# A change to a kernel

A Trainium2 kernel in Tile for eight cores. Each change is traced through the code before it is run; then its result is given, and at the end why.

## The inputs

From the reference program:

~~~python
D_MODEL = 1024
BATCH = 1
SEQ = 1024
DEPTH = 1
GRID_W = 64
D_MIX = D_MODEL
GDN_WIDTH = D_MIX // 2
NA_WIDTH = D_MIX - GDN_WIDTH
GDN_HEAD_DIM = 128
GDN_HEADS = GDN_WIDTH // GDN_HEAD_DIM
NA_HEAD_DIM = 64
NA_HEADS = NA_WIDTH // NA_HEAD_DIM
CONV_WIDTH = 5
GDN_CHUNK = 64
GDN_CONV_CH = 3 * GDN_WIDTH
NA_WIN_R = 8
NA_WIN_C = 16
NA_QBLK_C = 16
NA_KSPAN_C = NA_QBLK_C + NA_WIN_C
D_FF = 4 * D_MODEL
DEEPNORM_ALPHA = (2 * DEPTH) ** 0.25
DEEPNORM_BETA = (8 * DEPTH) ** -0.25
LN_EPS = 1e-5
RMS_EPS = 1e-6
SPLIT_POINTS = (3 * GDN_WIDTH, 4 * GDN_WIDTH, 4 * GDN_WIDTH + 2 * GDN_HEADS, 4 * GDN_WIDTH + 4 * GDN_HEADS)
D_IN = 4 * GDN_WIDTH + 4 * GDN_HEADS + 3 * NA_WIDTH
kernel_name = "hybrid_gdn_natten_deepnorm_encoder"
_first_inputs = setup_float32
_narrow_inputs = setup_float32
~~~

## The kernel

This version passes the check below.

~~~python
import math
from contextlib import ExitStack
import ml_dtypes
import numpy as np
import concourse.bass as bass
from concourse import mybir
from concourse import replica_groups as rgp
F32 = mybir.dt.float32
BF = mybir.dt.bfloat16
ACT = mybir.ActivationFunctionType
ALU = mybir.AluOpType
AX = mybir.AxisListType
PSUM = bass.MemoryType.PSUM
T = 1024
D = 1024
NT = 8
ALPHA = 2 ** 0.25
LN_EPS = 1e-5
RMS_EPS = 1e-6
NEGBIG = -1e30
PAD = 160
RL1 = 2 * PAD + 465
SPANS = (0, 8, 24, 32)
def input_shard_spec():
    return {}
def _na_valid(own_reversed):
    t = np.arange(T)
    act = T - 1 - t if own_reversed else t
    r, c = act // 64, act % 64
    r0 = np.clip(r - 4, 0, 8)
    c0 = np.clip(c - 8, 0, 48)
    rv = (r[None, :] >= r0[:, None]) & (r[None, :] < r0[:, None] + 8)
    cv = (c[None, :] >= c0[:, None]) & (c[None, :] < c0[:, None] + 16)
    return rv & cv
def _na_masks():
    out = np.zeros((2, 128, 3, 384), np.float32)
    for d in range(2):
        v = _na_valid(bool(d))
        for ti, j in enumerate((0, 1, 3)):
            q = np.arange(8)[:, None] * 64 + 16 * j + np.arange(16)[None, :]
            k = np.arange(12)[:, None] * 64 + SPANS[j] + np.arange(32)[None, :]
            m = v[q.reshape(-1)][:, k.reshape(-1)]
            assert (m.sum(1) == 128).all()
            out[d, :, ti, :] = np.where(m, 0.0, NEGBIG)[::-1]
    return out.reshape(2, 128, 3 * 384)
NROW = 50
def _consts():
    i = np.arange(128)
    eye = np.eye(128)
    perm = np.stack([eye, eye[::-1]])
    lv = np.zeros((128, 7, 128))
    for n in range(7):
        b = 1 << n
        s, c = i[:, None], i[None, :]
        lv[:, n, :] = -1.0 * ((s // (2 * b) == c // (2 * b)) & ((s // b) % 2 == 0) & ((c // b) % 2 == 1))
    neg = np.where(i[None, :] < i[:, None], -30000.0, 0.0)
    nw = np.zeros((128, 256))
    nw[:64, :128] = 1.0 / 64
    nw[64:, :128] = RMS_EPS / 64
    nw[64:, 128:] = 1.0 / 64
    nw[:64, 128:] = RMS_EPS / 64
    tri = (i[:, None] <= i[None, :]).astype(np.float32)
    sl = (i[:, None] > i[None, :]).astype(np.float32)
    cb = np.concatenate([eye, np.ones((128, 128)), tri, sl, neg, eye[::-1], nw, np.full((128, 128), 1.0 / 128),
                         lv.reshape(128, 896)], axis=1)
    cf = np.concatenate([tri, sl, np.ones((128, 128)), eye[::-1]], axis=1)
    rp = np.zeros((2, 15, 15))
    for d in range(2):
        for r in range(15):
            rp[d, r, (r // 5) * 5 + 4 - r % 5 if d == 1 else r] = 1.0
    bf = ml_dtypes.bfloat16
    return cb.astype(bf), cf.astype(np.float32), perm.astype(bf), rp.astype(bf)
def kernel(tc, ins, outs):
    with ExitStack() as st:
        _body(tc, ins, outs, st)
def _body(tc, ins, outs, st):
    nc = tc.nc
    pe, act, dve, pool, sp = nc.tensor, nc.scalar, nc.vector, nc.gpsimd, nc.sync
    GROUPS = [list(range(8))]
    cb, cf, perm, rp = _consts()
    h_cb = nc.inline_tensor(cb, name="k_cb")
    h_cf = nc.inline_tensor(cf, name="k_cf")
    h_perm = nc.inline_tensor(perm, name="k_perm")
    h_rp = nc.inline_tensor(rp, name="k_rp")
    h_mask = nc.inline_tensor(_na_masks().astype(ml_dtypes.bfloat16), name="k_mask")
    NCB = cb.shape[1]
    ET = mybir.EngineType
    pre0 = act.preload_act_table_set("natural_log_exp_and_others")
    pid = nc.partition_id()
    dr = pid // 4
    hd = pid % 4
    def pl(name, side, bufs=1, stack=None, **kw):
        return (stack or st).enter_context(tc.tile_pool(name=name, bufs=bufs, side=side, **kw))
    ps = st.enter_context(tc.tile_pool(name="ps", bufs=1, space=PSUM))
    P1 = pl("persist", "left")
    WB = pl("wbuf", "left", bufs=3)
    projst, mixst, lnst = ExitStack(), ExitStack(), ExitStack()
    EA = pl("early", "left", stack=projst)
    MB = pl("mixb", "right", stack=mixst)
    LN = pl("lnin", "right", stack=lnst)
    TAGS = {"A": 2, "G": 4, "N": 1, "O": 1}
    def bank(name, dt=F32, tag="A"):
        return ps.tile([128, 512 if dt == F32 else 1024], dt, name=name, tag=tag, bufs=TAGS[tag])
    def v3(ap, c=128):
        return ap.rearrange("p (a c) -> p a c", c=c)
    def v2(ap):
        return ap.rearrange("p a c -> p (a c)")
    def bc(ap, n=128):
        return ap.unsqueeze(2).to_broadcast([128, ap.shape[1], n])
    x = ins["x"][0]
    w_in = ins["w_in"][0]
    cbt = P1.tile([128, NCB], BF, name="cbt")
    eye, ones_b, tri_b, sl_b, neg, flip = [cbt[:, 128 * i:128 * i + 128] for i in range(6)]
    nwt = cbt[:, 768:1024]
    mean_b = cbt[:, 1024:1152]
    lvm = cbt[:, 1152:2048]
    cft = P1.tile([128, 512], F32, name="cft")
    tri, sl, ones_f, flip_f = [cft[:, 128 * i:128 * i + 128] for i in range(4)]
    pm = P1.tile([128, 128], BF, name="pm")
    rowsA = P1.tile([16, 128], BF, name="rowsA")
    rowsC = P1.tile([15, 128], BF, name="rowsC")
    rows = P1.tile([NROW, 128], BF, name="rows")
    perm_rows = P1.tile([15, 15], BF, name="perm_rows")
    al2 = P1.tile([128, 16], BF, name="al2")
    WQ, WK, WV, WNQ, WNK, WNV, WAB = [128 * i for i in range(7)]
    wraw = EA.tile([128, 8, 784], BF, name="wraw")
    spq = [None]
    in_manual = [False]
    def after(ins, other):
        tc.add_manual_dep(ins.ins, other.ins.name, mybir.DependencyInfo(mybir.DependencyClass.Sync, mybir.DependencyReason.DATA), reason="order of loads")
    def spd(out, in_):
        if spq[0] is None or in_manual[0]:
            spq[0] = sp.dma_start(out=out, in_=in_)
        else:
            with tc.issue_after(spq[0].ins):
                spq[0] = sp.dma_start(out=out, in_=in_)
        return spq[0]
    def wcol(dst, off, width=128):
        spd(wraw[:, :, dst:dst + width], w_in[:, bass.ds(off, width)].rearrange("(k p) f -> p k f", p=128))
    wz = EA.tile([128, 8, 512], BF, name="wz")
    xt = [LN.tile([128, D], BF, name=f"xt{i}") for i in range(6)]
    rps = LN.tile([1, 4 * RL1], BF, name="rps")
    bias = MB.tile([128, 6, 384], BF, name="bias")
    bmask = EA.tile([128, 3, 384], BF, name="bmask")
    strip = nc.dram_tensor("rp_strip", [2 * RL1], BF)
    dj = nc.dram_tensor("rp_cols", [2, 3, 16, 19, 32], BF)
    Zt = [[MB.tile([128, 4, 128], BF, name=f"Z{n}_{h}") for h in range(2)] for n in range(1, 7)]
    wlt = [[MB.tile([128, 4, 128], BF, name=f"wl{n}_{h}") for h in range(2)] for n in range(1, 7)]
    eye4 = eye.unsqueeze(1).to_broadcast([128, 4, 128])
    def const(name, v):
        t = P1.tile([128, 1], F32, name=name)
        dve.memset(t[:], v)
        return t
    def x_load(i):
        spd(xt[i][:], x[bass.ds(dr * ((7 - 2 * i) * 128) + i * 128, 128), :])
    def early_loads():
        act.dma_start(out=cbt[:, 0:1152], in_=h_cb[:, 0:1152])
        act.dma_start(out=rowsA[0:8, :], in_=ins["ln_in_g"].rearrange("(k p) -> k p", p=128))
        act.dma_start(out=rowsA[8:16, :], in_=ins["ln_in_b"].rearrange("(k p) -> k p", p=128))
        act.dma_start(out=al2[:, 0:8], in_=ins["a_log"].rearrange("a b c -> (a b c)").partition_broadcast(128))
        act.dma_start(out=al2[:, 8:16], in_=ins["dt_bias"].rearrange("a b c -> (a b c)").partition_broadcast(128))
        x_load(0)
        spd(pm[:], h_perm[bass.ds(dr, 1)].rearrange("a p f -> (a p) f"))
        x_load(1)
        x_load(2)
        x_load(3)
        x_load(4)
        spd(wraw[:, :, WAB:WAB + 16], w_in[:, 2048:2064].rearrange("(k p) f -> p k f", p=128))
        x_load(5)
        wcol(WK, hd * 128 + 512)
        wcol(WV, hd * 128 + 1024)
        wcol(WQ, hd * 128)
        spd(cft[:], h_cf[:, :])
        spd(cbt[:, 1152:NCB], h_cb[:, 1152:NCB])
        spd(v2(bmask[:]), h_mask[bass.ds(dr, 1)].rearrange("a p f -> (a p) f"))
        wcol(WNK, hd * 128 + 2576)
        wcol(WNQ, hd * 128 + 2064)
        wcol(WNV, hd * 128 + 3088)
        spd(wz[:], w_in[:, 1536:2048].rearrange("(k p) f -> p k f", p=128))
    def vec_dmas():
        for s in (1, 2, 0):
            pool.dma_start(out=rowsC[5 * s:5 * s + 5, :], in_=ins["conv_w"][0, :, bass.ds(hd * 128 + s * 512, 128)])
        pool.dma_start(out=perm_rows[:], in_=h_rp[bass.ds(dr, 1)].rearrange("a p f -> (a p) f"))
        src = ins["rpb"].rearrange("l h r c -> l h (r c)")[0, bass.ds(hd * 2, 2), :]
        pool.dma_start(out=v3(rps[:], RL1)[:, 0:2, PAD:PAD + 465], in_=src.unsqueeze(0))
        pool.dma_start(out=rows[0:1, :], in_=ins["gdn_norm_g"][:, :])
    def vec_dmas2():
        pool.dma_start(out=rows[1:33, :], in_=ins["b1"][0].rearrange("(k p) -> k p", p=128))
        pool.dma_start(out=rows[33:34, 0:64], in_=ins["na_norm_g"][:, :])
        pool.dma_start(out=rows[33:34, 64:128], in_=ins["na_norm_g"][:, :])
        pool.dma_start(out=rows[34:42, :], in_=ins["ln1_g"][0].rearrange("(k p) -> k p", p=128))
        pool.dma_start(out=rows[42:50, :], in_=ins["ln1_b"][0].rearrange("(k p) -> k p", p=128))
    def flip_rpb():
        r4 = v3(rps[:], RL1)
        pool.tensor_copy(out=r4[:, 2:4, PAD:PAD + 465], in_=r4[:, 0:2, PAD:PAD + 465][:, :, ::-1])
        spd(strip[:].unsqueeze(0), rps[0:1, bass.ds(dr * 2 * RL1, 2 * RL1)])
    def dj_dmas():
        a0 = strip[:]
        for h in range(2):
            for ti, sh in enumerate((0, 8, 16)):
                spd(dj[h, ti], bass.AP(a0.tensor, h * RL1 + PAD - sh, [[1, 16], [31, 19], [1, 32]]))
    bias_last = []
    def bias_dmas():
        dj0 = dj[:]
        for h in range(2):
            for ti in range(3):
                bias_last.append(spd(bias[:, h * 3 + ti, :], bass.AP(dj0.tensor, (h * 3 + ti) * 16 * 608, [[32, 8], [608, 16], [1, 384]])))
    def part(ap, n, odd):
        return ap.rearrange("p i (m two b) -> p i m two b", two=2, b=1 << n)[:, :, :, odd, :]
    def zinit():
        for n in range(1, 7):
            for h in range(2):
                pool.tensor_copy(out=part(Zt[n - 1][h][:], n, 1), in_=part(eye4, n, 1))
    def wlinit():
        for n in range(1, 7):
            for h in range(2):
                pool.memset(part(wlt[n - 1][h][:], n, 0), 0.0)
    cols = P1.tile([128, 65], F32, name="cols")
    colsb = P1.tile([128, 15], BF, name="colsb")
    cols1a = P1.tile([128, 16], F32, name="cols1a")
    dg = EA.tile([128, 15, 128], BF, name="dg")
    def taps():
        pcols = bank("pcols", tag="N")
        pe.matmul(pcols[:, 0:15], lhsT=rowsC[:], rhs=perm_rows[:], start=True, stop=True)
        dve.tensor_copy(out=colsb[:], in_=pcols[:, 0:15])
        for s in (1, 2, 0):
            pool.tensor_tensor(out=dg[:, 5 * s:5 * s + 5, :], in0=eye.unsqueeze(1).to_broadcast([128, 5, 128]),
                               in1=colsb[:, 5 * s:5 * s + 5].unsqueeze(2).to_broadcast([128, 5, 128]), op=ALU.mult)
    def other_cols():
        pcols = bank("pcols2", tag="N")
        pe.matmul(pcols[:, 0:NROW], lhsT=rows[:], rhs=eye[0:NROW, 0:NROW], start=True, stop=True)
        dve.tensor_copy(out=cols[:, 15:65], in_=pcols[:, 0:NROW])
        dve.tensor_scalar(out=cols1a[:], in0=cols[:, 49:65], scalar1=ALPHA, scalar2=None, op0=ALU.mult)
    colsA = P1.tile([128, 16], F32, name="colsA")
    xT = EA.tile([128, 8, 768], BF, name="xT")
    mvs, rss, pts = {}, {}, {}
    def ln_stats(i):
        mv = LN.tile([128, 2], F32, name=f"mv{i}")
        bs = LN.tile([128, 2, 6], F32, name=f"bs{i}")
        rs = LN.tile([128, 1], F32, name=f"rs{i}")
        dve.bn_stats(out=bs[:, 0, :], in_=xt[i][:, 0:512])
        dve.bn_stats(out=bs[:, 1, :], in_=xt[i][:, 512:1024])
        dve.bn_aggr(out=mv[:], in_=bs[:])
        if i == 5:
            rv = LN.tile([128, 1], F32, name="rv5")
            dve.tensor_scalar(out=rv[:], in0=mv[:, 1:2], scalar1=LN_EPS, scalar2=None, op0=ALU.add)
            pool.tensor_tensor(out=rs[:], in0=rv[:], in1=mhalf[:], op=ALU.pow)
            mvs[i], rss[i] = mv, rs
            return
        act.activation(out=rs[:], in_=mv[:, 1:2], func=ACT.Ln, bias=epsln[:])
        act.activation(out=rs[:], in_=rs[:], func=ACT.Exp, scale=-0.5)
        mvs[i], rss[i] = mv, rs
    def ln_stats_act(i):
        mv = LN.tile([128, 2], F32, name=f"mv{i}")
        rs = LN.tile([128, 1], F32, name=f"rs{i}")
        jk = LN.tile([128, D], BF, name="jk", tag="jk", bufs=1)
        act.activation(out=jk[:], in_=xt[i][:], func=ACT.Copy, scale=-1.0 / D, accum_out=mv[:, 0:1])
        act.activation(out=jk[:], in_=xt[i][:], func=ACT.Square, bias=mv[:, 0:1], accum_out=mv[:, 1:2])
        act.activation(out=rs[:], in_=mv[:, 1:2], func=ACT.Ln, scale=1.0 / D, bias=epsln[:])
        act.activation(out=rs[:], in_=rs[:], func=ACT.Exp, scale=-0.5)
        mvs[i], rss[i] = mv, rs
        negated.add(i)
    negated = set()
    def ln_apply_a(i):
        xn = LN.tile([128, D], BF, name="xn", tag="xn", bufs=4)
        dve.tensor_scalar(out=xn[:], in0=xt[i][:], scalar1=mvs[i][:, 0:1], scalar2=rss[i][:], op0=ALU.add if i in negated else ALU.subtract, op1=ALU.mult)
        xns[i] = xn
    xns = {}
    def ln_apply(i):
        ln_apply_a(i)
        ln_apply_t(i)
    def ln_apply_t(i):
        xn = xns[i]
        gp, a = i // 4, i % 4
        if a == 0:
            pts[gp] = [bank(f"pt{gp}{m}", BF, tag=tg) for m, tg in enumerate("GGGG" if gp == 0 else "AA")]
        w = 512 if gp == 0 else 256
        per = 2 if gp == 0 else 4
        for k in range(8):
            o = (k % per) * w + a * 128
            pe.transpose(pts[gp][k // per][:, o:o + 128], xn[:, k * 128:(k + 1) * 128], pm[:])
    def ln_evac(gp, k, on_act):
        w = 512 if gp == 0 else 256
        per = 2 if gp == 0 else 4
        src = pts[gp][k // per][:, (k % per) * w:(k % per) * w + w]
        o = xT[:, k, gp * 512:gp * 512 + w]
        if on_act:
            act.activation(out=o, in_=src, func=ACT.Identity, scale=colsA[:, k:k + 1], bias=colsA[:, 8 + k:9 + k])
        else:
            dve.tensor_scalar(out=o, in0=src, scalar1=colsA[:, k:k + 1], scalar2=colsA[:, 8 + k:9 + k], op0=ALU.mult, op1=ALU.add)
    def proj(off, lo, n, tag="A"):
        p = bank("pj", tag=tag)
        for m, k in enumerate((0, 2, 1, 4, 3, 5, 6, 7)):
            pe.matmul(p[:, 0:n], lhsT=wraw[:, k, off:off + 128], rhs=xT[:, k, lo:lo + n], start=(m == 0), stop=(m == 7))
        return p
    hx = [EA.tile([128, 516], BF, name=f"hx{s}") for s in range(3)]
    own = [MB.tile([128, 512], BF, name=f"own{s}") for s in range(3)]
    snd = [MB.tile([128, 512], BF, name=f"snd{s}") for s in range(3)]
    rcv = [MB.tile([128, 512], BF, name=f"rcv{s}") for s in range(3)]
    abx = P1.tile([128, 4, 16], F32, name="abx")
    ext = P1.tile([128, 4, 16], F32, name="ext")
    gbt = P1.tile([128, 4, 16], F32, name="gbt")
    nea = P1.tile([128, 8], F32, name="nea")
    gbo = P1.tile([128, 2, 4], F32, name="gbo")
    absel = P1.tile([128, 4, 2], F32, name="absel")
    absnd = P1.tile([128, 4, 2], F32, name="absnd")
    abrcv = P1.tile([128, 4, 2], F32, name="abrcv")
    SEC = (WQ, WK, WV)
    def ab_prep():
        act.activation(out=nea[:], in_=al2[:, 0:8], func=ACT.Exp)
    def ab_proj():
        p = bank("pab", tag="O")
        for i in range(4):
            for k in range(8):
                pe.matmul(p[:, i * 16:(i + 1) * 16], lhsT=xT[:, k, i * 128:(i + 1) * 128], rhs=wraw[:, k, WAB:WAB + 16], start=(k == 0), stop=(k == 7))
        pab = v3(p[:, 0:64], 16)
        dve.tensor_tensor(out=abx[:, :, 0:8], in0=pab[:, :, 0:8], in1=al2[:, 8:16].unsqueeze(1).to_broadcast([128, 4, 8]), op=ALU.add)
        dve.tensor_scalar(out=ext[:, :, 8:16], in0=pab[:, :, 8:16], scalar1=-1.0, scalar2=80.0, op0=ALU.mult, op1=ALU.min)
        dve.scalar_tensor_tensor(out=ext[:, :, 0:8], in0=abx[:, :, 0:8], scalar=-1.0, in1=abx[:, :, 0:8], op0=ALU.mult, op1=ALU.min)
    def ab_act():
        act.activation(out=ext[:], in_=ext[:], func=ACT.Exp)
        act.activation(out=abx[:, :, 8:16], in_=ext[:, :, 0:8], func=ACT.Ln, bias=1.0)
    def ab_fin():
        dve.tensor_scalar(out=gbt[:, :, 8:16], in0=ext[:, :, 8:16], scalar1=1.0, scalar2=None, op0=ALU.add)
        dve.reciprocal(out=gbt[:, :, 8:16], in_=gbt[:, :, 8:16])
        dve.scalar_tensor_tensor(out=gbt[:, :, 0:8], in0=abx[:, :, 0:8], scalar=0.0, in1=abx[:, :, 8:16], op0=ALU.max, op1=ALU.add)
        dve.scalar_tensor_tensor(out=gbt[:, :, 0:8], in0=gbt[:, :, 0:8], scalar=-1.0, in1=nea[:].unsqueeze(1).to_broadcast([128, 4, 8]), op0=ALU.mult, op1=ALU.mult)
        peer = hd + 4 - dr * 4
        for e in range(2):
            dve.tensor_copy(out=absel[:, :, e:e + 1], in_=gbt[:, :, bass.ds(peer + 8 * e, 1)])
        for e in range(2):
            dve.tensor_copy(out=gbo[:, e, :], in_=gbt[:, :, bass.ds(pid + 8 * e, 1)].rearrange("p a b -> p (a b)"))
    def ab_flip():
        p = bank("pabf", tag="O")
        pe.matmul(p[:, 0:8], lhsT=flip_f, rhs=absel[:].rearrange("p a b -> p (a b)"), start=True, stop=True)
        dve.tensor_copy(out=absnd[:], in_=v3(p[:, 0:8], 2)[:, ::-1, :])
    def section_proj(s):
        p = proj(SEC[s], 0, 512, tag="G")
        if s == 1:
            dve.tensor_copy(out=hx[s][:, 2:514], in_=p[:])
        else:
            act.copy(out=hx[s][:, 2:514], in_=p[:])
    xh2 = EA.tile([128, 8, 2], BF, name="xh2")
    def halo_x():
        for m in range(2):
            o = xh2[:, 4 * m:4 * m + 4, :]
            g_, b_ = [colsA[:, c + 4 * m:c + 4 * m + 4].unsqueeze(2).to_broadcast([128, 4, 2]) for c in (0, 8)]
            t = EA.tile([128, 4, 2], F32, name=f"xh2f{m}")
            dve.tensor_tensor(out=t[:], in0=v3(pts[1][m][:], 256)[:, :, 0:2], in1=g_, op=ALU.mult)
            dve.tensor_tensor(out=o, in0=t[:], in1=b_, op=ALU.add)
    def halos():
        p = bank("phalo", tag="N")
        for s in (1, 2, 0):
            for k in range(8):
                pe.matmul(p[:, 2 * s:2 * s + 2], lhsT=wraw[:, k, SEC[s]:SEC[s] + 128], rhs=xh2[:, k, :], start=(k == 0), stop=(k == 7))
        for s in (1, 2, 0):
            dve.tensor_copy(out=hx[s][:, 514:516], in_=p[:, 2 * s:2 * s + 2])
    silu = {}
    def section_conv(s):
        p = bank("pconv", tag="G")
        for tap in range(5):
            pe.matmul(p[:], lhsT=dg[:, 5 * s + tap, :], rhs=hx[s][:, tap:tap + 512], start=(tap == 0), stop=(tap == 4))
        act.activation(out=own[s][:], in_=p[:], func=ACT.Silu)
        silu[s] = dve.tensor_copy(out=snd[s][:], in_=own[s][:, ::-1])
    GBL = {}
    def sm(name, n=4, dt=F32):
        return P1.tile([128, n], dt, name=name)
    bet, exs, ngc, Es, egs = {}, {}, {}, {}, {}
    gtm = [[MB.tile([128, 4, 128], BF, name=f"gt{h}{m}", tag=f"gt{m}", bufs=1) for m in range(2)] for h in range(2)]
    def gates0(h, g, beta):
        ghb, glo = sm(f"ghb{h}", 4, BF), sm(f"glo{h}")
        first = dve.tensor_copy(out=ghb[:], in_=g)
        dve.tensor_tensor(out=glo[:], in0=g, in1=ghb[:], op=ALU.subtract)
        for i in range(4):
            dve.tensor_scalar(out=gtm[h][0][:, i, :], in0=tri_b, scalar1=g[:, i:i + 1], scalar2=None, op0=ALU.mult)
        for i in range(4):
            dve.tensor_scalar(out=gtm[h][1][:, i, :], in0=tri_b, scalar1=glo[:, i:i + 1], scalar2=None, op0=ALU.mult)
        bet[h] = beta
        return first
    def gates1(h, g):
        pgc = bank("pgc", tag="O")
        pe.matmul(pgc[:, 0:4], lhsT=tri, rhs=g, start=True, stop=True)
        pe.matmul(pgc[:, 4:8], lhsT=sl, rhs=g, start=True, stop=True)
        pe.matmul(pgc[:, 8:12], lhsT=ones_f, rhs=g, start=True, stop=True)
        ex, negc = sm(f"ex{h}", 12), sm(f"negc{h}")
        E_, eg = MB.tile([128, 4, 128], BF, name=f"E{h}"), MB.tile([128, 4, 128], BF, name=f"eg{h}")
        gh, gl = v2(gtm[h][0][:]), v2(gtm[h][1][:])
        p = bank("pdt", tag="G")
        pe.matmul(p[:], lhsT=sl_b, rhs=gh, start=True, stop=False)
        pe.matmul(p[:], lhsT=sl_b, rhs=gl, start=False, stop=False)
        pe.matmul(v3(p[:]), lhsT=eye, rhs=neg.unsqueeze(1).to_broadcast([128, 4, 128]), start=False, stop=True)
        act.activation(out=ex[:], in_=pgc[:, 0:12], func=ACT.Exp)
        act.activation(out=v2(E_[:]), in_=p[:], func=ACT.Exp)
        p = bank("pgb", tag="G")
        pe.matmul(p[:], lhsT=ones_b, rhs=gh, start=True, stop=False)
        pe.matmul(p[:], lhsT=ones_b, rhs=gl, start=False, stop=True)
        last = act.activation(out=v2(eg[:]), in_=p[:], func=ACT.Exp)
        dve.tensor_scalar(out=negc[:], in0=ex[:, 0:4], scalar1=-1.0, scalar2=None, op0=ALU.mult)
        exs[h], ngc[h], Es[h], egs[h] = ex, negc, E_, eg
        return last
    OWN = P1.tile([128, 8, 128], BF, name="OWN")
    xaT = P1.tile([128, 8, 128], BF, name="xaT")
    zs = P1.tile([128, 512], BF, name="zs")
    def own_tokens():
        own_tile = nc.s_assert_within(hd + dr * (3 - hd * 2), 0, 3)
        pool.tensor_copy(out=OWN[:], in_=xT[:].rearrange("p k (a c) -> p k a c", c=128)[:, :, bass.ds(own_tile, 1), :].rearrange("p k a c -> p k (a c)"))
    zc = P1.tile([128, 512], F32, name="zc")
    ze = P1.tile([128, 512], F32, name="ze")
    def gate_mm():
        pz = bank("pz", tag="G")
        for e in range(4):
            for k in range(8):
                pe.matmul(pz[:, e * 128:(e + 1) * 128], lhsT=wz[:, k, e * 128:(e + 1) * 128], rhs=OWN[:, k, :], start=(k == 0), stop=(k == 7))
        act.copy(out=zc[:], in_=pz[:])
        pool.tensor_scalar(out=ze[:], in0=zc[:], scalar1=-80.0, scalar2=None, op0=ALU.max)
    def gate_act(m):
        if m == 0:
            act.activation(out=ze[:], in_=ze[:], func=ACT.Exp, scale=-1.0)
        elif m == 1:
            act.activation(out=ze[:], in_=ze[:], func=ACT.Ln, bias=1.0)
        else:
            act.activation(out=ze[:], in_=ze[:], func=ACT.Exp, scale=-1.0)
    def ch(s, n):
        return own[s][:, n * 128:(n + 1) * 128] if n < 4 else rcv[s][:, (n - 4) * 128:(n - 3) * 128]
    def hs_(s, h):
        return own[s][:] if h == 0 else rcv[s][:]
    ss = P1.tile([128, 16], F32, name="ss")
    bp, kds, rinv = sm("bp", 8), sm("kds", 8), sm("rinv", 8)
    rk = sm("rk", 8)
    sqs = {}
    def sumsq_a(s, h):
        sq = sqs[s, h] = MB.tile([128, 512], BF, name="sq", tag="sq", bufs=2)
        dve.tensor_tensor(out=sq[:], in0=hs_(s, h), in1=hs_(s, h), op=ALU.mult)
    def sumsq_b(s, h, col):
        sq = sqs[s, h]
        p = bank("pss", tag="N")
        for i in range(4):
            pe.matmul(p[:, i:i + 1], lhsT=sq[:, i * 128:(i + 1) * 128], rhs=ones_b[:, 0:1], start=True, stop=True)
        dve.tensor_scalar(out=ss[:, col:col + 4], in0=p[:, 0:4], scalar1=RMS_EPS if s == 1 else 0.0, scalar2=None, op0=ALU.add)
    def sumsq(s, h, col):
        sumsq_a(s, h)
        sumsq_b(s, h, col)
    pkk = {}
    def start_a(h):
        c4 = slice(4 * h, 4 * h + 4)
        dve.reciprocal(out=bp[:, c4], in_=ss[:, c4])
        dve.tensor_tensor(out=bp[:, c4], in0=bp[:, c4], in1=bet[h], op=ALU.mult)
    def start_kk(h):
        p = pkk[h] = bank("pkk", tag="G")
        for i in range(4):
            pe.matmul(p[:, i * 128:(i + 1) * 128], lhsT=ch(1, 4 * h + i), rhs=ch(1, 4 * h + i), start=True, stop=True)
    vT = MB.tile([128, 12, 64], BF, name="vT")
    def na_v():
        p = proj(WNV, 0, 512, tag="G")
        act.copy(out=v2(vT[:, 0:8, :]), in_=p[:])
    epsln = const("epsln", LN_EPS)
    epso = const("epso", 128.0 * RMS_EPS * RMS_EPS)
    mhalf = const("mhalf", -0.5)
    in_manual[0] = True
    reg = ExitStack()
    reg.enter_context(tc.manual_schedule())
    if True:
        early_loads()
        dve.memset(rps[:], 0.0)
        for s in range(3):
            dve.memset(hx[s][:, 0:2], 0.0)
        vec_dmas()
        wlinit()
        zinit()
        pcolA = bank("pcolA", tag="A")
        pe.matmul(pcolA[:, 0:16], lhsT=rowsA[:], rhs=eye[0:16, 0:16], start=True, stop=True)
        dummy = bank("dummy", tag="O")
        def warm(n):
            for _ in range(n):
                pe.matmul(dummy[:], lhsT=eye, rhs=cbt[:, 0:512], start=True, stop=True)
        warm(8)
        ln_stats(0)
        dve.tensor_copy(out=colsA[:], in_=pcolA[:, 0:16])
        ln_stats(1)
        ln_apply(0)
        warm(2)
        ln_stats_act(2)
        ln_stats(3)
        ln_apply(1)
        warm(3)
        ln_stats(4)
        ln_apply(2)
        ln_apply(3)
        flip_rpb()
        taps()
        warm(1)
        ab_prep()
        for k in (0, 1, 4, 5):
            ln_evac(0, k, False)
        for k in (2, 3, 6, 7):
            ln_evac(0, k, True)
        own_tokens()
        vec_dmas2()
        section_proj(1)
        ab_proj()
        ab_act()
        section_proj(2)
        act.preload_act_table_set("silu_and_others")
        ln_apply(4)
        halo_x()
        ab_fin()
        section_proj(0)
        ab_flip()
        halos()
        ln_stats(5)
        section_conv(1)
        gates0(0, gbo[:, 0, :], gbo[:, 1, :])
        section_conv(2)
        sumsq_a(1, 0)
        section_conv(0)
        dj_dmas()
        bias_dmas()
        pre2 = act.preload_act_table_set("natural_log_exp_and_others")
    def peer_of(arm, rank):
        src = rgp.logical_to_physical_core_id(arm.logical)
        dst = rgp.logical_to_physical_core_id(arm.logical - arm.logical % 8 + rank)
        return rgp.CoreAddress.from_physical(dst), rgp.get_dma_mask_from_physical(src, dst)
    with tc.collective(replica_groups=GROUPS, shared_outs=[abrcv[:]] + [r_[:] for r_ in rcv], sems=4, stream="pair", alternate_barrier_sems=True) as cc:
        cnt = None
        for arm in tc.SwitchCoreId([ET.Pool], n=128):
            to, mask = peer_of(arm, arm.logical % 8 ^ 4)
            assert cnt in (None, bin(mask).count("1"))
            cnt = bin(mask).count("1")
            kw = dict(pid=to.pnc, routing_id=to.rid, dma_engine_mask=mask)
            cc.remote_dma(abrcv[:], absnd[:], remote_sem=cc.sems[3], **kw)
            for s in (1, 2, 0):
                cc.remote_dma(rcv[s][:], snd[s][:], remote_sem=cc.sems[s], **kw)
        cc.wait_inc(cc.sems[3], cnt, acquire=[abrcv[:]])
        for s in (1, 2, 0):
            cc.wait_inc(cc.sems[s], cnt, acquire=[rcv[s][:]])
    rcvd = P1.tile([128, 1], BF, name="rcvd")
    wout = P1.tile([128, 8, 1024], BF, name="wout")
    w1v = ins["w1"][0].rearrange("(k p) f -> p k f", p=128)
    w2v = ins["w2"][0].rearrange("(k p) f -> p k f", p=128)
    w1c, w2c = [], []
    def load_w(P, which, c):
        if which == 1:
            t = P.tile([128, 8, 512], BF, name=f"w1c{c}", tag="wc")
            spd(t[:], w1v[:, :, c * 512:(c + 1) * 512])
            w1c.append(t)
        else:
            t = P.tile([128, 4, 1024], BF, name=f"w2c{c}", tag="wc")
            spd(t[:], w2v[:, 4 * c:4 * c + 4, :])
            w2c.append(t)
    gb1 = [abrcv[:, :, e:e + 1].rearrange("p a b -> p (a b)") for e in range(2)]
    gates0(1, gb1[0], gb1[1])
    sumsq_a(1, 1)
    gates1(0, gbo[:, 0, :])
    sumsq_b(1, 0, 0)
    start_kk(0)
    start_a(0)
    gates1(1, gb1[0])
    sumsq_b(1, 1, 4)
    start_kk(1)
    start_a(1)
    gate_mm()
    ln_apply_a(5)
    ln_apply_t(5)
    lnst.close()
    GB = pl("gdn", "right", stack=mixst, reuse_waits="tile")
    def t1k(name, **kw):
        return GB.tile([128, 4, 128], BF, name=name, **kw)
    def lev(n):
        return lvm[:, n * 128:(n + 1) * 128].unsqueeze(1).to_broadcast([128, 4, 128])
    def pp(ap, n):
        return ap.rearrange("p (i m b) -> p i m b", i=4, b=1 << n)
    wt = [t1k(f"wt{h}") for h in range(2)]
    X = [t1k(f"X{h}") for h in range(2)]
    XT = [t1k(f"XT{h}") for h in range(2)]
    kd = [t1k(f"kd{h}") for h in range(2)]
    pq = [t1k(f"pq{h}") for h in range(2)]
    qd = [t1k(f"qd{h}") for h in range(2)]
    igl = [t1k(f"igl{h}") for h in range(2)]
    MT = [t1k(f"MT{h}") for h in range(2)]
    QP = [t1k(f"QP{h}") for h in range(2)]
    r = [GB.tile([128, 4, 256], BF, name=f"r{h}") for h in range(2)]
    uw = [GB.tile([128, 4, 256], BF, name=f"uw{h}") for h in range(2)]
    def start_wt(h):
        p = pkk[h]
        for i in range(4):
            dve.scalar_tensor_tensor(out=wt[h][:, i, :], in0=p[:, i * 128:(i + 1) * 128], scalar=bp[:, 4 * h + i:4 * h + i + 1],
                                     in1=Es[h][:, i, :], op0=ALU.mult, op1=ALU.mult)
        dve.tensor_tensor(out=XT[h][:], in0=wt[h][:], in1=lev(0), op=ALU.mult)
        dve.tensor_tensor(out=XT[h][:], in0=XT[h][:], in1=eye4, op=ALU.add)
        for n in range(1, 7):
            e = dve if n in (1, 2) else pool
            e.tensor_tensor(out=part(wlt[n - 1][h][:], n, 1), in0=part(wt[h][:], n, 1), in1=part(lev(n), n, 1), op=ALU.mult)
    def start_x(h):
        p = bank("pxt", BF, tag="G")
        for i in range(4):
            pe.transpose(p[:, i * 128:(i + 1) * 128], XT[h][:, i, :], eye)
        act.copy(out=X[h][:], in_=v3(p[:, 0:512]))
    def lz(n, h):
        Z = Zt[n - 1][h]
        p = bank("pZ", tag="G")
        pe.matmul(pp(p[:, 0:256], n), lhsT=eye, rhs=part(eye4, n, 0), start=True, stop=False)
        for i in range(4):
            pe.matmul(p[:, i * 64:(i + 1) * 64].rearrange("p (m b) -> p m b", b=1 << n), lhsT=wlt[n - 1][h][:, i, :], rhs=part(X[h][:], n, 0)[:, i], start=False, stop=(i == 3))
        act.copy(out=part(Z[:], n, 0), in_=pp(p[:, 0:256], n))
    def lx(n, h):
        Z = Zt[n - 1][h]
        if n < 6:
            px = bank("pX", tag="G")
            for i in range(4):
                pe.matmul(px[:, i * 64:(i + 1) * 64].rearrange("p (m b) -> p m b", b=1 << n), lhsT=XT[h][:, i, :], rhs=part(Z[:], n, 0)[:, i], start=True, stop=True)
            dve.tensor_copy(out=part(X[h][:], n, 0), in_=pp(px[:, 0:256], n))
        p = bank("pXT", tag="G")
        for i in range(4):
            pe.matmul(p[:, i * 64:(i + 1) * 64].rearrange("p (m b) -> p m b", b=1 << n), lhsT=Z[:, i, :], rhs=part(XT[h][:], n, 1)[:, i], start=True, stop=True)
        act.copy(out=part(XT[h][:], n, 1), in_=pp(p[:, 0:256], n))
    def keys(h):
        c4 = slice(4 * h, 4 * h + 4)
        dve.tensor_tensor(out=kds[:, c4], in0=bp[:, c4], in1=exs[h][:, 4:8], op=ALU.mult)
        act.activation(out=rk[:, c4], in_=ss[:, c4], func=ACT.Ln)
        act.activation(out=rinv[:, c4], in_=rk[:, c4], func=ACT.Exp, scale=0.5)
        p = bank("pkt", BF)
        p2 = bank("pvt", BF)
        for i in range(4):
            pe.transpose(p[:, i * 128:(i + 1) * 128], ch(1, 4 * h + i), eye)
        for i in range(4):
            pe.transpose(p2[:, i * 128:(i + 1) * 128], ch(2, 4 * h + i), eye)
        dve.tensor_tensor(out=r[h][:, :, 128:256], in0=v3(p[:, 0:512]), in1=bc(ngc[h][:]), op=ALU.mult)
        for i in range(4):
            act.activation(out=r[h][:, i, 0:128], in_=p2[:, i * 128:(i + 1) * 128], func=ACT.Copy, scale=rinv[:, 4 * h + i:4 * h + i + 1])
        dve.tensor_tensor(out=kd[h][:], in0=v3(p[:, 0:512]), in1=bc(kds[:, c4]), op=ALU.mult)
    def queries(h):
        p = bank("pkq", tag="G")
        for i in range(4):
            pe.matmul(p[:, i * 128:(i + 1) * 128], lhsT=ch(1, 4 * h + i), rhs=ch(0, 4 * h + i), start=True, stop=True)
        for i in range(4):
            dve.scalar_tensor_tensor(out=pq[h][:, i, :], in0=p[:, i * 128:(i + 1) * 128], scalar=bp[:, 4 * h + i:4 * h + i + 1],
                                     in1=Es[h][:, i, :], op0=ALU.mult, op1=ALU.mult)
        pool.tensor_tensor(out=v2(qd[h][:]), in0=hs_(0, h), in1=v2(egs[h][:]), op=ALU.mult)
        pool.tensor_tensor(out=igl[h][:], in0=eye4, in1=bc(exs[h][:, 8:12]), op=ALU.mult)
    def fin_uw(h):
        for i2 in range(2):
            p = bank("puw", tag="GA"[h])
            for a in range(2):
                i = 2 * i2 + a
                pe.matmul(p[:, a * 256:(a + 1) * 256], lhsT=XT[h][:, i, :], rhs=r[h][:, i, :], start=True, stop=True)
            o = uw[h][:, 2 * i2:2 * i2 + 2, :]
            (act.copy if i2 == 0 else dve.tensor_copy)(out=o, in_=v3(p[:], 256))
    def fin_mq(h):
        p = bank("pM", tag="GA"[h])
        for i in range(4):
            pe.matmul(p[:, i * 128:(i + 1) * 128], lhsT=uw[h][:, i, 128:256], rhs=kd[h][:, i, :], start=True, stop=True)
        dve.tensor_tensor(out=MT[h][:], in0=v3(p[:]), in1=igl[h][:], op=ALU.add)
        p = bank("pQ", tag="GA"[h])
        for i in range(4):
            pe.matmul(p[:, i * 128:(i + 1) * 128], lhsT=uw[h][:, i, 128:256], rhs=pq[h][:, i, :], start=True, stop=True)
        dve.tensor_tensor(out=QP[h][:], in0=v3(p[:]), in1=qd[h][:], op=ALU.add)
    SGW = 132
    cmb = GB.tile([128, 8, SGW + 128], BF, name="cmb")
    sg = cmb[:, :, 0:SGW]
    nas = cmb[:, :, SGW:SGW + 128]
    def slot(n):
        return bass.ds(dr * (7 - 2 * n) + n, 1)
    scan = {"S": None}
    def scan_chunk(n):
        h, i = n // 4, n % 4
        if i == 0:
            scan["b"] = [bank("pSa", tag="G"), bank("pSb", tag="G")], [bank("poa", tag="G"), bank("pob", tag="G")]
        pS, pO = scan["b"]
        c = slice((i // 2) * 128, (i // 2) * 128 + 128)
        pSn, pon = pS[i % 2], pO[i % 2]
        S = scan["S"]
        if n < NT - 1:
            pe.matmul(pSn[:, c], lhsT=kd[h][:, i, :], rhs=uw[h][:, i, 0:128], start=True, stop=(n == 0))
            if n > 0:
                pe.matmul(pSn[:, c], lhsT=MT[h][:, i, :], rhs=S[:], start=False, stop=True)
        pe.matmul(pon[:, c], lhsT=uw[h][:, i, 0:128], rhs=pq[h][:, i, :], start=True, stop=(n == 0))
        if n > 0:
            pe.matmul(pon[:, c], lhsT=S[:], rhs=QP[h][:, i, :], start=False, stop=True)
        if n < NT - 1:
            S = GB.tile([128, 128], BF, name="S", tag="S", bufs=3)
            act.copy(out=S[:], in_=pSn[:, c])
            scan["S"] = S
        o = sg[:, slot(n), 0:128].rearrange("p a c -> p (a c)")
        dve.tensor_copy(out=o if n < 4 else o[:, ::-1], in_=pon[:, c])
    nq = MB.tile([128, 4, 128], BF, name="nq")
    nk = MB.tile([128, 12, 64], BF, name="nk")
    vblk = MB.tile([128, 3, 4, 128], BF, name="vblk")
    vx = MB.tile([128, 12, 256], BF, name="vx")
    ona = GB.tile([128, 512], BF, name="ona")
    onav = v3(ona[:], 64)
    def na_bias():
        for h in range(2):
            for ti in range(3):
                pool.tensor_tensor(out=bias[:, 3 * h + ti, :], in0=bias[:, 3 * h + ti, :], in1=bmask[:, ti, :], op=ALU.add)
    def na_k():
        p = proj(WNK, 0, 512, tag="G")
        act.copy(out=v2(nk[:, 0:8, :]), in_=p[:])
    def na_q():
        p = proj(WNQ, 0, 512)
        act.activation(out=nq[:].rearrange("p j (r c) -> p r j c", c=16), in_=p[:].rearrange("p (r j c) -> p r j c", j=4, c=16), func=ACT.Copy, scale=0.125)
    def na_k2():
        p = proj(WNK, 512, 256)
        act.copy(out=v2(nk[:, 8:12, :]), in_=p[:, 0:256])
    def na_v2():
        p = proj(WNV, 512, 256)
        act.copy(out=v2(vT[:, 8:12, :]), in_=p[:, 0:256])
    def na_vblk():
        for j in range(4):
            pool.tensor_copy(out=vblk[:, :, j, :].rearrange("p b (r c) -> p b r c", c=32),
                            in_=vT[:, :, SPANS[j]:SPANS[j] + 32].rearrange("p (b r) c -> p b r c", r=4))
    def na_vx():
        pool.memset(vx[:, :, 64:192], 1.0)
        for b0, nb in ((0, 8), (8, 4)):
            p = bank("pvx", BF)
            for b in range(nb):
                pe.transpose(p[:, b * 128:(b + 1) * 128], vblk[:, (b0 + b) // 4, (b0 + b) % 4, :], eye)
            pv = v3(p[:, 0:nb * 128])
            cp = act.copy
            cp(out=vx[:, b0:b0 + nb, 0:64], in_=pv[:, :, 0:64])
            cp(out=vx[:, b0:b0 + nb, 192:256], in_=pv[:, :, 64:128])
    po_ = {}
    prs, prts = {}, {}
    def na_sc(s):
        h, j = s // 4, s % 4
        hp = slice(64 * h, 64 * h + 64)
        p = bank("psc", tag="A")
        ti = (0, 1, 1, 2)[j]
        pe.matmul(p[:, 0:384], lhsT=flip, rhs=bias[:, h * 3 + ti, :], start=True, stop=False)
        pe.matmul(p[:, 0:384], lhsT=nq[hp, j, :], rhs=nk[hp, :, SPANS[j]:SPANS[j] + 32], start=False, stop=True)
        nm = GB.tile([128, 1], F32, name="nm", tag="nm", bufs=4)
        dve.tensor_reduce(out=nm[:], in_=p[:, 0:384], axis=AX.X, op=ALU.max, negate=True)
        pr = prs[s] = GB.tile([128, 384], BF, name="pr", tag="pr", bufs=2)
        act.activation(out=pr[:], in_=p[:, 0:384], func=ACT.Exp, bias=nm[:])
    def na_tr(s):
        pr = prs[s]
        pt = bank("ppt", BF, tag="N")
        for b in range(3):
            pe.transpose(pt[:, b * 128:(b + 1) * 128], pr[:, b * 128:(b + 1) * 128], eye)
        prt = prts[s] = GB.tile([128, 384], BF, name="prt", tag="prt", bufs=4)
        dve.tensor_copy(out=prt[:], in_=pt[:, 0:384])
    def na_pv(s):
        h, j = s // 4, s % 4
        if j == 0:
            po_[h] = bank("pno", tag="O")
        po, prt = po_[h], prts[s]
        for b in range(3):
            pe.matmul(po[:, j * 128:(j + 1) * 128], lhsT=vx[:, b * 4 + j, 128 * h:128 * h + 128], rhs=prt[:, b * 128:(b + 1) * 128], start=(b == 0), stop=(b == 2))
    def na_step(s):
        if s < 8:
            na_sc(s)
        if 0 <= s - 1 < 8:
            na_tr(s - 1)
        for d in {2: (0,), 3: (1,), 4: (2,), 5: (3,), 8: (4, 5), 9: (6,), 10: (7,)}.get(s, ()):
            na_pv(d)
    lnn = {}
    def na_norm_a(h, c0, c1):
        po = po_[h]
        sqn = GB.tile([128, 512], BF, name="sqn", tag="sqn", bufs=1)
        act.activation(out=sqn[:, c0:c1], in_=po[:, c0:c1], func=ACT.Square)
        lnn[h, c0] = sqn
    def na_norm_b(h, c0, c1):
        hp = slice(64 * h, 64 * h + 64)
        sqn = lnn[h, c0]
        pn = bank("pns", tag="N")
        pe.matmul(pn[:, c0:c1], lhsT=nwt[:, 128 * h:128 * h + 128], rhs=sqn[:, c0:c1], start=True, stop=True)
        if c0 == 0:
            lnn[h] = GB.tile([128, 512], F32, name="ln_", tag="ln_", bufs=1)
        ln_ = lnn[h]
        act.activation(out=ln_[hp, c0:c1], in_=pn[hp, c0:c1], func=ACT.Ln)
        act.activation(out=ln_[hp, c0:c1], in_=ln_[hp, c0:c1], func=ACT.Exp, scale=-0.5)
    def na_norm_c(h):
        hp = slice(64 * h, 64 * h + 64)
        pv, lv = [t[hp, :].rearrange("p (j r c) -> p r j c", j=4, c=16) for t in (po_[h], lnn[h])]
        for e in range(2):
            o = nas[hp, 0:4, 64 * e:64 * e + 64].rearrange("p a (j c) -> p a j c", c=16)
            dve.tensor_tensor(out=o, in0=pv[:, e::2], in1=lv[:, e::2], op=ALU.mult)
    def na_mirror():
        dve.tensor_copy(out=nas[:, 4:8, :], in_=nas[:, 0:4, :][:, ::-1, :])
    if True:
        start_wt(0)
        start_x(0)
        start_wt(1)
        na_v()
        arrived = dve.tensor_copy(out=rcvd[:], in_=rcv[0][:, 0:1])
        spd(wout[:], ins["w_out"][0].rearrange("(k p) f -> p k f", p=128))
        after(spq[0], arrived)
        for c in range(3):
            load_w(WB, 1, c)
        lz(1, 0)
        start_x(1)
        na_k()
        for k in range(4):
            ln_evac(1, k, False)
            ln_evac(1, 4 + k, True)
        lx(1, 0)
        na_q()
        lz(1, 1)
        sumsq_a(0, 0)
        na_v2()
        lx(1, 1)
        na_vblk()
        lz(2, 0)
        na_k2()
        sumsq_b(0, 0, 8)
        lz(2, 1)
        lx(2, 0)
        keys(0)
        lx(2, 1)
        sumsq_a(0, 1)
        lz(3, 0)
        na_vx()
        sumsq_b(0, 1, 12)
        pool.memset(sg[:, :, 128:SGW], 0.0)
        for n in range(NT):
            pool.tensor_copy(out=sg[:, slot(n), 128:129].rearrange("p a c -> p (a c)"), in_=ss[:, 8 + n:9 + n])
        other_cols()
        na_bias()
    projst.close()
    WB2 = pl("wbuf2", "left", bufs=5, reuse_waits="tile")
    if True:
        for c in range(3, 8):
            load_w(WB2, 1, c)
        lz(3, 1)
        lx(3, 0)
        keys(1)
        lx(3, 1)
        lz(4, 0)
        queries(0)
        na_step(0)
        lz(4, 1)
        lx(4, 0)
        na_step(1)
        lx(4, 1)
        lz(5, 0)
        queries(1)
        na_step(2)
        lz(5, 1)
        lx(5, 0)
        na_step(3)
        lx(5, 1)
        lz(6, 0)
        na_step(4)
        lz(6, 1)
        lx(6, 0)
        fin_uw(0)
        na_step(5)
        lx(6, 1)
        fin_mq(0)
        scan_chunk(0)
        fin_uw(1)
        na_step(6)
        scan_chunk(1)
        fin_mq(1)
        na_norm_a(0, 0, 512)
        na_step(7)
        scan_chunk(2)
        na_norm_b(0, 0, 512)
        scan_chunk(3)
        na_norm_c(0)
        scan_chunk(4)
        na_step(8)
        na_step(9)
        na_step(10)
        scan_chunk(5)
        na_norm_a(1, 0, 512)
        scan_chunk(6)
        na_norm_b(1, 0, 512)
        scan_chunk(7)
        na_norm_c(1)
        na_mirror()
        for g in range(3):
            gate_act(g)
        dve.scalar_tensor_tensor(out=zs[:], in0=zc[:], scalar=cols[:, 15:16], in1=ze[:], op0=ALU.mult, op1=ALU.mult)
    reg.close()
    in_manual[0] = False
    def a2a(dst, src):
        with tc.collective(replica_groups=GROUPS, shared_outs=[dst[:]], sems=1) as cc:
            (recv,) = cc.sems
            inc = cc.remote_dma_broadcast_einops(dst[:], src[:], remote_sem=recv, rearrange="R P S F -> S P R F")
            cc.wait_inc(recv, inc, acquire=[dst[:]])
    rall = P1.tile([128, 8, SGW + 128], BF, name="rall")
    rg = rall[:, :, 0:SGW]
    rna = rall[:, :, SGW:SGW + 128]
    a2a(rall, cmb)
    dve.tensor_scalar(out=xaT[:], in0=OWN[:], scalar1=ALPHA, scalar2=None, op0=ALU.mult)
    ont = P1.tile([128, 4, 128], BF, name="ont")
    osum = P1.tile([128, 512], BF, name="osum")
    dve.tensor_tensor(out=v3(osum[:]), in0=rg[:, 0:4, 0:128], in1=rg[:, 4:8, 0:128], op=ALU.add)
    got = dve.tensor_scalar(out=ont[:], in0=rna[:, bass.ds(dr * 4, 4), :], scalar1=cols[:, 48:49], scalar2=None, op0=ALU.mult)
    mixst.close()
    LB = pl("late", "right", reuse_waits="tile")
    WB3 = pl("wbuf3", "right", bufs=5, reuse_waits="tile")
    g2b = LB.tile([128, D], BF, name="g2b")
    b2b = LB.tile([128, D], BF, name="b2b")
    b2r = LB.tile([1, D], BF, name="b2r")
    for c in range(5):
        load_w(WB3, 2, c)
        if c == 0:
            after(spq[0], got)
    spd(g2b[:], ins["ln2_g"][0].partition_broadcast(128))
    spd(b2b[:], ins["ln2_b"][0].partition_broadcast(128))
    spd(b2r[:], ins["b2"][:, :])
    for c in range(5, 8):
        load_w(WB, 2, c)
    def warm_after(n, ins):
        with tc.issue_after(ins.ins):
            d = bank("warm", tag="A")
            for _ in range(n):
                pe.matmul(d[:], lhsT=eye, rhs=cbt[:, 0:512], start=True, stop=True)
    osq = LB.tile([128, 512], BF, name="osq")
    act.activation(out=osq[:], in_=osum[:], func=ACT.Square)
    ssc = LB.tile([128, 4], BF, name="ssc")
    dve.tensor_scalar(out=ssc[:], in0=rg[:, 0:4, 128:129].rearrange("p a c -> p (a c)"), scalar1=128.0 * RMS_EPS, scalar2=None, op0=ALU.mult)
    p = bank("pos")
    for i in range(4):
        pe.matmul(p[:, i * 128:(i + 1) * 128], lhsT=ssc[:, i:i + 1].to_broadcast([128, 128]), rhs=eye, start=(i == 0), stop=False)
    pe.matmul(p[:], lhsT=mean_b, rhs=osq[:], start=False, stop=True)
    orn = LB.tile([128, 512], BF, name="orn")
    oln = LB.tile([128, 512], F32, name="oln")
    act.activation(out=oln[:], in_=p[:], func=ACT.Ln, bias=epso[:])
    act.activation(out=orn[:], in_=oln[:], func=ACT.Exp, scale=-0.5)
    ozg = LB.tile([128, 512], BF, name="ozg")
    dve.tensor_tensor(out=ozg[:], in0=osum[:], in1=zs[:], op=ALU.mult)
    og = LB.tile([128, 512], BF, name="og")
    dve.tensor_tensor(out=og[:], in0=ozg[:], in1=orn[:], op=ALU.mult)
    pm1 = [bank("pm1a", tag="O"), bank("pm1b", tag="N")]
    for hf in range(2):
        for kk in range(4):
            pe.matmul(pm1[hf][:, kk * 128:(kk + 1) * 128], lhsT=xaT[:, 4 * hf + kk, :], rhs=eye, start=(kk == 0), stop=False)
    for hf in range(2):
        for m in range(4):
            pe.matmul(pm1[hf][:], lhsT=ont[:, m, :], rhs=wout[:, 4 + m, hf * 512:(hf + 1) * 512], start=False, stop=False)
    for hf in range(2):
        for m in range(4):
            pe.matmul(pm1[hf][:], lhsT=og[:, m * 128:(m + 1) * 128], rhs=wout[:, m, hf * 512:(hf + 1) * 512], start=False, stop=(m == 3))
    def norm_stats(banks, nm):
        bs = LB.tile([128, 2, 6], F32, name=f"bs{nm}")
        mv = LB.tile([128, 2], F32, name=f"mv{nm}")
        rs = LB.tile([128, 1], F32, name=f"rs{nm}")
        for hf in range(2):
            dve.bn_stats(out=bs[:, hf, :], in_=banks[hf][:])
        dve.bn_aggr(out=mv[:], in_=bs[:])
        act.activation(out=rs[:], in_=mv[:, 1:2], func=ACT.Ln, bias=epsln[:])
        act.activation(out=rs[:], in_=rs[:], func=ACT.Exp, scale=-0.5)
        return mv, rs
    mv1, rs1 = norm_stats(pm1, "1")
    xh = LB.tile([128, D], BF, name="xh")
    nmr = LB.tile([128, 1], F32, name="nmr")
    dve.tensor_scalar(out=nmr[:], in0=mv1[:, 0:1], scalar1=rs1[:], scalar2=-1.0, op0=ALU.mult, op1=ALU.mult)
    dve.tensor_scalar(out=xh[:, 0:512], in0=pm1[0][:], scalar1=mv1[:, 0:1], scalar2=rs1[:], op0=ALU.subtract, op1=ALU.mult)
    act.activation(out=xh[:, 512:1024], in_=pm1[1][:], func=ACT.Identity, scale=rs1[:], bias=nmr[:])
    x1T = LB.tile([128, 8, 128], BF, name="x1T")
    x1a = LB.tile([128, 8, 128], BF, name="x1a")
    px = [bank("px1", BF), bank("px2", BF)]
    for k in (0, 4, 1, 5, 2, 6, 3, 7):
        pe.transpose(px[k // 4][:, (k % 4) * 128:(k % 4) * 128 + 128], xh[:, k * 128:(k + 1) * 128], pm[:])
    for k in (0, 4, 1, 5, 2, 6, 3, 7):
        src = px[k // 4][:, (k % 4) * 128:(k % 4) * 128 + 128]
        if k >= 4:
            act.activation(out=x1T[:, k, :], in_=src, func=ACT.Identity, scale=cols[:, 49 + k:50 + k], bias=cols[:, 57 + k:58 + k])
        else:
            dve.tensor_scalar(out=x1T[:, k, :], in0=src, scalar1=cols[:, 49 + k:50 + k], scalar2=cols[:, 57 + k:58 + k], op0=ALU.mult, op1=ALU.add)
    dve.tensor_scalar(out=x1a[:], in0=x1T[:], scalar1=ALPHA, scalar2=None, op0=ALU.mult)
    hT = LB.tile([128, 32, 128], BF, name="hT")
    for c in range(8):
        p = bank("pf1", tag="G")
        rl = LB.tile([128, 512], F32, name="rl", tag="rl", bufs=3)
        for f in range(4):
            for k in range(8):
                pe.matmul(p[:, f * 128:(f + 1) * 128], lhsT=w1c[c][:, k, f * 128:(f + 1) * 128], rhs=x1T[:, k, :], start=(k == 0), stop=(k == 7))
        for f in range(4):
            fs = slice(f * 128, (f + 1) * 128)
            act.activation(out=rl[:, fs], in_=p[:, fs], func=ACT.Relu, bias=cols[:, 16 + 4 * c + f:17 + 4 * c + f])
        dve.tensor_tensor(out=hT[:, 4 * c:4 * c + 4, :].rearrange("p a c -> p (a c)"), in0=rl[:], in1=rl[:], op=ALU.mult)
    pm2 = [bank("pm2a", tag="O"), bank("pm2b", tag="N")]
    for hf in range(2):
        pe.matmul(pm2[hf][:], lhsT=ones_b[0:1, :], rhs=b2r[0:1, hf * 512:(hf + 1) * 512], start=True, stop=False)
        for kk in range(4):
            pe.matmul(pm2[hf][:, kk * 128:(kk + 1) * 128], lhsT=x1a[:, 4 * hf + kk, :], rhs=eye, start=False, stop=False)
    for hf in range(2):
        for f in range(32):
            pe.matmul(pm2[hf][:], lhsT=hT[:, f, :], rhs=w2c[f // 4][:, f % 4, hf * 512:(hf + 1) * 512], start=False, stop=(f == 31))
    mv2, rs2 = norm_stats(pm2, "2")
    yt = LB.tile([128, 512], F32, name="yt")
    yb = LB.tile([128, 512], BF, name="yb")
    fin = LB.tile([128, D], BF, name="fin")
    nm2 = LB.tile([128, 1], F32, name="nm2")
    dve.scalar_tensor_tensor(out=yt[:], in0=pm2[0][:], scalar=mv2[:, 0:1], in1=g2b[:, 0:512], op0=ALU.subtract, op1=ALU.mult)
    dve.tensor_scalar(out=nm2[:], in0=mv2[:, 0:1], scalar1=rs2[:], scalar2=-1.0, op0=ALU.mult, op1=ALU.mult)
    act.activation(out=yb[:], in_=pm2[1][:], func=ACT.Identity, scale=rs2[:], bias=nm2[:])
    dve.scalar_tensor_tensor(out=fin[:, 0:512], in0=yt[:], scalar=rs2[:], in1=b2b[:, 0:512], op0=ALU.mult, op1=ALU.add)
    dve.tensor_tensor(out=yb[:], in0=yb[:], in1=g2b[:, 512:1024], op=ALU.mult)
    dve.tensor_tensor(out=fin[:, 512:1024], in0=yb[:], in1=b2b[:, 512:1024], op=ALU.add)
    al = LB.tile([128, 8, D], BF, name="al")
    with tc.If(pid == 0):
        sp.dma_start(out=outs[0][0, 0:128, :], in_=fin[:])
    with tc.collective(replica_groups=GROUPS, shared_outs=[al[:]], sems=4, stream="gather", alternate_barrier_sems=True) as cc:
        cnts = {}
        for arm in tc.SwitchCoreId([ET.Pool], n=128):
            me = arm.logical % 8
            if me == 0:
                cc.wait_entry_barrier(synchronizes=[])
                continue
            to, mask = peer_of(arm, 0)
            assert cnts.setdefault(me, bin(mask).count("1")) == bin(mask).count("1")
            for hf in range(4):
                hs = slice(hf * 256, (hf + 1) * 256)
                cc.remote_dma(al[:, me, hs], fin[:, hs], remote_sem=cc.sems[hf], pid=to.pnc, routing_id=to.rid, dma_engine_mask=mask)
        with tc.If(pid == 0):
            for hf in range(4):
                hs = slice(hf * 256, (hf + 1) * 256)
                cc.wait_inc(cc.sems[hf], sum(cnts.values()), acquire=[al[:, 1:8, hs]])
    with tc.If(pid == 0):
        o = outs[0][0].rearrange("(r p) f -> p r f", p=128)
        for hf in range(4):
            hs = slice(hf * 256, (hf + 1) * 256)
            sp.dma_start(out=o[:, 1:8, hs], in_=al[:, 1:8, hs])
~~~

## The check

Each version is built for the chip and then run in the instruction-level simulator with its race detector on. The run must end, and the outputs must be finite and agree with the reference within bounds. A version can fail by a data race, a semaphore race, a deadlock, NaN or inf, wrong values, a read of memory that it has not written, or a refusal by the build. The simulator fills memory that was never written with NaN and refuses most reads of bytes that still belong to an earlier tile. Tile gives a tile its slot at its first write; tiles of one tag take their slots in the order in which the code first writes them, while other ready work may be reordered; a deadlock over slots is found when the kernel is built. The race detector takes semaphore waits and drains, with what follows from them, as order. Queue order serves between TensorE's matmuls and transposes, except in the row-tile case below; on another engine it does not order a compute instruction's write after an earlier compute instruction's read, whatever the distance. It also counts as data races, when nothing orders them, two engines on one PSUM bank and 32-partition quadrant, reads included; two matmuls from different row tiles of one tiling mode into one bank and quadrant; and two Pool instructions in which different Q7 cores both read or both write the same 16 partitions, the cores being counted from each operand's start partition. A wait on an engine's compute instruction covers its earlier compute instructions. Most reads of SBUF or PSUM bytes last written under another tensor's name are refused, padding included.

## Change 1, to the kernel above

~~~diff
--- before.py
+++ after.py
@@ -848,28 +848,29 @@
         fin_mq(0)
         scan_chunk(0)
         fin_uw(1)
+        na_norm_a(0, 0, 512)
         na_step(6)
         scan_chunk(1)
+        na_norm_b(0, 0, 512)
         fin_mq(1)
-        na_norm_a(0, 0, 512)
         na_step(7)
         scan_chunk(2)
-        na_norm_b(0, 0, 512)
+        na_norm_c(0)
         scan_chunk(3)
-        na_norm_c(0)
+        na_step(8)
         scan_chunk(4)
-        na_step(8)
         na_step(9)
         na_step(10)
+        na_norm_a(1, 0, 512)
         scan_chunk(5)
-        na_norm_a(1, 0, 512)
+        na_norm_b(1, 0, 512)
         scan_chunk(6)
-        na_norm_b(1, 0, 512)
+        na_norm_c(1)
         scan_chunk(7)
-        na_norm_c(1)
         na_mirror()
         for g in range(3):
             gate_act(g)
+        warm(10)
         dve.scalar_tensor_tensor(out=zs[:], in0=zc[:], scalar=cols[:, 15:16], in1=ze[:], op0=ALU.mult, op1=ALU.mult)
     reg.close()
     in_manual[0] = False
~~~

### Trace

1. The hunk, in order.
   - `na_norm_a(0, 0, 512)` moves from after `fin_mq(1)` to before `na_step(6)`. It reads `po_[0]` (PSUM tag "O") and writes `sqn` (SBUF tag, bufs=1).
   - `na_norm_b(0, ...)` moves before `fin_mq(1)`. It touches `pns` (PSUM tag "N", one bank) and `ln_` (bufs=1).
   - `na_norm_c(0)` moves before `scan_chunk(3)`. It reads `po_[0]` and `lnn[0]` and writes `nas`.
   - `na_step(8)` moves before `scan_chunk(4)`.
   - `na_norm_a(1)`, `na_norm_b(1)` and `na_norm_c(1)` each move one scan chunk earlier.
   - `warm(10)` is added after the three `gate_act` calls. It issues ten matmuls into `dummy[:]`, PSUM tag "O".

2. `na_norm_a(0)`: is `po_[0]` complete by then? The table in `na_step` gives `2: (0,), 3: (1,), 4: (2,), 5: (3,)`. So `na_pv(3)`, the last of head 0, is traced in `na_step(5)`, which stands above the moved line. The square reads all 512 written columns. Closed by `5: (3,)`.

3. `na_norm_b(0)`: tag "N" has one slot. The trace order is now `ppt` of `na_tr(5)` in `na_step(6)`, then `pns`, then `ppt` of `na_tr(6)` in `na_step(7)`. The `ppt` is read by `dve.tensor_copy(out=prt[:], ...)` before `pns` is traced. `pns` is last read by `act.activation(out=ln_[hp, c0:c1], in_=pn[hp, c0:c1], ...)` before the next `ppt`. Each tile is finished before its successor, so there is no cycle here.

4. `na_norm_c(0)` against `na_step(8)`: `na_pv(4)` has j == 0 and takes `bank("pno", tag="O")`, the single "O" slot. Does head 0's `pno` still have readers then? Its last reader is `pv[:, e::2]` in `na_norm_c(0)`, which is traced before `scan_chunk(3)`, and `na_step(8)` follows that chunk. That order holds.

5. Head 1: `na_step(10)` holds `na_pv(7)`, and `na_norm_a(1)` comes after it. `sqn`'s earlier reader is the `pns` matmul of `na_norm_b(0)`. `ln_`'s earlier reader is `na_norm_c(0)`. Both come before the second allocation. `prt` has bufs=4: the tile of `na_tr(7)` takes the slot of s=3, which was consumed in `na_step(5)`. `na_mirror()` still follows `na_norm_c(1)`. The moves are consistent.

6. Scan banks: `scan_chunk(4)` takes four "G" banks after `scan_chunk(3)` has issued its last copies. Nothing moved allocates "G". `na_step(8)` makes no `psc`, since `s < 8` is false. Closed.

7. `warm(10)`: is the name in scope, and which tile does it write? `warm` closes over `dummy = bank("dummy", tag="O")`, made once near the start. It is the same Python function, so the call resolves. No new tile is made, so the matmuls write the original `dummy`. The operands `eye` and `cbt[:, 0:512]` are persistent and legal.

8. Slot arithmetic for "O": `TAGS` gives `"O": 1`. First writes, in code order, are `dummy` (at `warm(8)`), `pab` (`ab_proj`), `pabf` (`ab_flip`), `pgc` twice (`gates1`), `pno` for head 0 and `pno` for head 1. Before the change the last access to `dummy` was `warm(1)` after `taps()`, ahead of `ab_proj()`, so the slot was released for `pab`. A tile's release depends on all its accessors, and those now include the ten matmuls of `warm(10)`, traced after `na_mirror()`.

9. Can those ten matmuls run early enough to free the slot? They are PE instructions inside `tc.manual_schedule()`, which `reg.close()` ends two lines later, so PE keeps the written order. `ab_proj`'s first matmul into `pab` precedes them on the PE queue. `pab` needs the one "O" slot, the slot waits for `dummy`'s release, the release waits for `warm(10)`, and `warm(10)` stands behind `pab` on PE. That is a cycle.

10. Could `dummy` instead be written in a stolen slot, giving a stale access or a bank conflict? That would need `pab` to receive the slot while an accessor of `dummy` is still outstanding, which the release rule excludes. The allocation stops first.

11. The reordered normalisation steps are sound; the added `warm(10)` is not. It extends `dummy`'s life across every other tenant of a one-slot tag, on every schedule. The forecast is that the build finds a slot deadlock, first met at `pab` waiting for `dummy`.

Verdict before the run: it deadlocks (chance of passing: 3 in 100).

### Result

The version deadlocked.

~~~text
concourse.bass_interp.DeadlockException: Deadlock detected!
Tile pab_439 (needed by I-440, InstMatmult from kernel.py::315) is waiting for a slot of tag 'O' of pool 'ps' (bufs=1); all of that tag's slots are held by dummy_272.
If the tiles on a line above must be live at the same time, raise bufs= for their tag or give some of them another tag.
Core 0, ins I-441, InstMatmult from kernel.py::315 deadlocked waiting for instruction I-440, InstMatmult from kernel.py::315 to start in instruction I-441
Core 0, ins I-442, InstMatmult from kernel.py::315 deadlocked waiting for instruction I-441, InstMatmult from kernel.py::315 to start in instruction I-442
Core 0, ins I-449, InstMatmult from kernel.py::315 deadlocked waiting for instruction I-447, InstMatmult from kernels/tile_own_0
~~~

## Trying a fix

Steps 8 and 9 found this fault: pab_439, needed by I-440, waits for tag 'O', bufs=1, held by dummy_272. The repair can give the late matmuls a tile of their own. All eight banks are allotted, so a fresh "A" tile fits better than another slot.

~~~diff
--- before.py
+++ after.py
@@ -871,5 +871,7 @@
         for g in range(3):
             gate_act(g)
-        warm(10)
+        hot = bank("hot", tag="A")
+        for _ in range(10):
+            pe.matmul(hot[:], lhsT=eye, rhs=cbt[:, 0:512], start=True, stop=True)
         dve.scalar_tensor_tensor(out=zs[:], in0=zc[:], scalar=cols[:, 15:16], in1=ze[:], op0=ALU.mult, op1=ALU.mult)
     reg.close()
~~~

`dummy` again ends at `warm(1)`, so `pab` gets its slot. `hot` follows `psc` of `na_step(7)` and the "A" tiles of `fin_mq(1)`, whose readers all stand earlier in the code, and it frees its bank before `pos`. No bank is added. The remaining risk is a fault in the moved normalisation steps that the deadlock hid; each one-slot tile there still has its last reader before its successor, so that risk looks small. Chance of passing: 93 in 100.

The patched version was refused by the build.

~~~text
(TensorCopy: I-1956)Source Kernel "test_kernel:timed_kernel"File "kernel.py",line 684 [INTERNAL_ERROR] [NCC_IBIR158] Access pattern out of bounds on instruction 'I-1956'. Pattern: [[2080,128],[-1,128]] - Please open a support ticket at https:/issues/new. You may also be able to obtain more information using the 'XLA_IR_DEBUG' and 'XLA_HLO_DEBUG' environment variables.
~~~

### A second try, on top of the first

The run shows no slot deadlock any more; a fault behind it shows. Line 684, counted in the printed kernel, is the `dve.tensor_copy` closing `scan_chunk`. Rows of 2080 are 8 * (SGW + 128), so the refused [[2080,128],[-1,128]] is its destination in `cmb`, `o[:, ::-1]`, of chunks 4 to 7. Its start is a register-held slot plus 127; read with a start below 127, 128 backward steps leave the tensor. That the verifier takes such a start here is likely, not shown; the message names no start, and the original order passed. Slots 0 to 7 are in range on every core. A repair can keep the values without a backward walk from a register-held start: reversing the PSUM source, whose start is fixed, writes the same bytes in the form chunks 0 to 3 use.

~~~diff
--- before.py
+++ after.py
@@ -682,5 +682,5 @@
             scan["S"] = S
         o = sg[:, slot(n), 0:128].rearrange("p a c -> p (a c)")
-        dve.tensor_copy(out=o if n < 4 else o[:, ::-1], in_=pon[:, c])
+        dve.tensor_copy(out=o, in_=pon[:, c] if n < 4 else pon[:, c][:, ::-1])
     nq = MB.tile([128, 4, 128], BF, name="nq")
     nk = MB.tile([128, 12, 64], BF, name="nk")
~~~

Element j of the slot still receives column 127 - j of the chunk, and the destination now steps forward as it does for chunks 0 to 3. The backward source starts at a fixed column, 127 or 255, of a 512-column bank, so its bounds are plain. `ab_flip` already reads PSUM backwards. Order, banks and tiles stay as they were. The risk is that the verifier objects to the start itself, which a forward walk would not cure. Chance of passing: 80 in 100.

The patched version passed the check.

The run confirms that both edits together satisfy the check, in simulation and not on a chip. The first cures the slot cycle; the second avoids the refused form by writing the same bytes forward. The second edit corrects no value: the copy does the same work in a form that the build accepts, so it only quiets the check. The second try's reading of the start was a guess, and no run shows why the original order passed with that form. Nothing is given up: the moves and ten matmuls stay. No other printed write combines a backward walk with a register-held start.

## Why change 1 failed

The rule that decides the first fault is Tile's: a slot is released only after all accessors of its tile, and a one-slot tag serves its tiles in the order of their first writes. In the passing kernel every call of `warm` stands before `ab_proj()`, so the tile had ended before its successor needed the bank.

The second fault concerns bounds, not slots. The verifier refused a backward walk in `cmb` whose start is partly held in a register. An access that steps down from its start needs that start at least count minus one above the lowest element; 128 elements need 127. The forward form needs no such margin below its start. The slot values themselves stay within 0 to 7. Which start the verifier used is not shown, and the kernel before the change passed with the same line, so what made the build refuse it after the first patch is not settled by these runs.

On a chip. The build stops while the instructions are being ordered, so no program exists and nothing reaches a chip.

The trace in hindsight. The forecast of a slot deadlock was right, and by the true cause; step 9 decided it.

Step 8 gives the first writes of "O" as ending at "`pno` for head 1". The code also has `pm1a` and `pm2a`, so the tag has nine tiles in all. Step 11 repeats the slip: `dummy`'s life does not stretch "across every other tenant". It covers six of the other eight: `pab`, `pabf`, `pgc` twice and `pno` twice. `pm1a` and `pm2a` come after `warm(10)`.

Step 9's "PE keeps the written order" rested on a guess about `manual_schedule`. The held I-441 and I-442 fit it, though they come from the same line as I-440 and write the same tile.

The failing result left the moved normalisation calls untested, since the build stopped first. The patched version keeps them and passed. The trace did not foresee the refusal of the backward destination in `scan_chunk`, a line that the change does not touch.

To carry over. When a late call is added to a helper that writes a tile made once, find that tile's tag and slot count and every tile of the tag first written in between. With one slot, and where the written order keeps the late call behind their first writes, the new accessor holds it past all of them.
